# A change to a kernel

A Trainium2 kernel in Tile. Each change is traced through the code before it is run; then its result is given, and at the end why.

## The inputs

From the reference program:

~~~python
D_MODEL = 1024
BATCH = 1
SEQ = 2048
DEPTH = 1
D_INNER = 2 * D_MODEL
CONV_WIDTH = 4
EPS = 1e-6
LRU_WIDTH = D_INNER // 4
LRU_HEADS = 8
LRU_HEAD_DIM = LRU_WIDTH // LRU_HEADS
LRU_C = 8.0
HG_WIDTH = D_INNER // 4
HG_HEAD_DIM = 128
HG_HEADS = HG_WIDTH // HG_HEAD_DIM
HG_CHUNK = 64
SSD_WIDTH = D_INNER // 2
SSD_HEAD_DIM = 64
SSD_HEADS = SSD_WIDTH // SSD_HEAD_DIM
SSD_GROUPS = 2
SSD_STATE = 128
SSD_CHUNK = 128
SSD_CONV_DIM = SSD_WIDTH + 2 * SSD_GROUPS * SSD_STATE
SPLIT_SIZES = (LRU_WIDTH, LRU_WIDTH,
               HG_WIDTH, HG_WIDTH, HG_WIDTH, HG_WIDTH,
               SSD_WIDTH, SSD_CONV_DIM, SSD_HEADS)
N_IN = sum(SPLIT_SIZES)
kernel_name = "hybrid_rglru_hgrn2_ssd_parallel_heads"
_first_inputs = setup_inputs
_narrow_inputs = setup_inputs
~~~

The reference program's inputs, by name, type and shape:

~~~text
x: float32 [1, 2048, 1024]
c: float32 [1, 1024]
norm_w: float32 [1, 1024]
w_ada: float32 [1, 1024, 3072]
b_ada: float32 [1, 3072]
w_in: float32 [1, 1024, 5648]
lru_conv_w: float32 [1, 4, 512]
lru_conv_b: float32 [1, 512]
lru_wa: float32 [1, 8, 64, 64]
lru_ba: float32 [1, 8, 64]
lru_wx: float32 [1, 8, 64, 64]
lru_bx: float32 [1, 8, 64]
lru_lambda: float32 [1, 512]
hg_lb_logits: float32 [1, 512]
hg_norm_w: float32 [1, 512]
ssd_conv_w: float32 [1, 4, 1536]
ssd_conv_b: float32 [1, 1536]
ssd_dt_bias: float32 [1, 16]
ssd_a_log: float32 [1, 16]
ssd_d: float32 [1, 16]
ssd_norm_w: float32 [1, 1024]
w_out: float32 [1, 2048, 1024]
final_norm_w: float32 [1024]
~~~

## The kernel

This version passes the check below.

~~~python
from contextlib import ExitStack
import concourse.bass as bass
import concourse.tile as tile
from concourse import mybir
from concourse._compat import with_exitstack
F32 = mybir.dt.float32
F32R = mybir.dt.float32r
BF16 = mybir.dt.bfloat16
U8 = mybir.dt.uint8
AF = mybir.ActivationFunctionType
ALU = mybir.AluOpType
MUL, ADD, SUB, MAX, MIN = ALU.mult, ALU.add, ALU.subtract, ALU.max, ALU.min
PSUM = bass.MemoryType.PSUM
DRAM = bass.MemoryType.DRAM
P = 128
D = 1024
KT = D // P
T = 2048
TB = 512
NTB = T // TB
EPS = 1e-6
C_LX, C_LG, C_HQ, C_HF, C_HI, C_HG, C_SZ, C_SX, C_DT = (
    0, 512, 1024, 1536, 2048, 2560, 3072, 4096, 5632)
_COLS = {}
_n = 0
for _name, _w in (("norm_w", 8), ("b_shift", 8), ("b_scale", 8), ("c", 8),
                  ("lcw", 16), ("lcb", 4), ("lba", 4), ("lbx", 4), ("lam", 4),
                  ("hlb", 4), ("hnw", 4), ("scw", 48), ("scb", 12),
                  ("snw", 8), ("sd", 8)):
    _COLS[_name] = (_n, _w)
    _n += _w
NCOL = _n
NTMP = 34
NW = 8
@with_exitstack
def trunk(ctx, tc, x, w_ada, w_in, w_out, wa, wx, cols, rows, ident_in,
          tri_in, masks_in, onehot_in, out):
    nc = tc.nc
    V, S, G, PE = nc.vector, nc.scalar, nc.gpsimd, nc.tensor
    cpool = ctx.enter_context(tc.tile_pool(name="cpool", bufs=1))
    dpool = ctx.enter_context(tc.tile_pool(name="dpool", bufs=1, space=DRAM))
    ps_mm = ctx.enter_context(tc.tile_pool(name="ps_mm", bufs=3, space=PSUM))
    ps_sc = ctx.enter_context(tc.tile_pool(name="ps_sc", bufs=2, space=PSUM))
    ps_oy = ctx.enter_context(tc.tile_pool(name="ps_oy", bufs=1, space=PSUM))
    ps_ms = ctx.enter_context(tc.tile_pool(name="ps_ms", bufs=2, space=PSUM))
    def bank(pool, tag, name, shape=(P, TB)):
        return pool.tile(list(shape), F32, tag=tag, name=name)
    def act(o, i, f, **kw):
        S.activation(o, i, f, **kw)
    def tt(e, o, a, b, op):
        e.tensor_tensor(o, a, b, op=op)
    def stt(o, a, s, b, op0, op1):
        V.scalar_tensor_tensor(o, a, s, b, op0=op0, op1=op1)
    ident = cpool.tile([P, P], F32, name="ident")
    nc.sync.dma_start(ident, ident_in)
    col = cpool.tile([P, NCOL], F32, name="col")
    nc.sync.dma_start(col, cols)
    def cc(name, i=0, n=1):
        s = _COLS[name][0]
        return col[:, s + i:s + i + n]
    ones = cpool.tile([P, P], F32, name="ones")
    V.memset(ones, 1.0)
    tri = cpool.tile([P, P], F32, name="tri")
    maskd = cpool.tile([P, 32], F32, name="maskd")
    masks = cpool.tile([P, 5, 32], U8, name="masks")
    rowp = cpool.tile([P, 32], F32, name="rowp")
    ohf = cpool.tile([64, 8], F32, name="ohf")
    wab = cpool.tile([P, 2, 4, P], F32, name="wab")
    gsc = cpool.tile([P, 2, 8], F32, name="gsc")
    omlb = cpool.tile([P, 2, 4], F32, name="omlb")
    cpos = cpool.tile([P, 2, 4], F32, name="cpos")
    aneg = cpool.tile([P, 16], F32, name="aneg")
    cond = cpool.tile([P, 8], F32, name="cond")
    dhalf = cpool.tile([P, 8], F32, name="dhalf")
    halo = cpool.tile([P, 16, 3], F32, name="halo")
    lcar = cpool.tile([P, 4], F32, name="lcar")
    epsc = cpool.tile([P, 2], F32, name="epsc")
    ssq = cpool.tile([P, 3, 16], F32, name="ssq")
    rstd = cpool.tile([P, 3, 16], F32, name="rstd")
    yscr = [dpool.tile([4, P, 16, P], F32, name=f"yscr{i}") for i in range(NTB)]
    hp = ctx.enter_context(tc.tile_pool(name="hp", bufs=16))
    wp = ctx.enter_context(tc.tile_pool(name="wp", bufs=NW))
    tp = ctx.enter_context(tc.tile_pool(name="tp", bufs=2))
    ph1 = ExitStack()
    hpool = ph1.enter_context(tc.tile_pool(name="hpool", bufs=1))
    def tmp(name, shape=(P, TB), dt=F32, bufs=None):
        n = 1
        for d_ in shape[1:]:
            n *= d_
        if n * (2 if dt == BF16 else 4) >= 2048 and bufs is None:
            return tp.tile(list(shape), dt, tag="t", name=name, bufs=NTMP)
        kw = {} if bufs is None else {"bufs": bufs}
        return tp.tile(list(shape), dt, tag=name, name=name, **kw)
    def softplus(o, i, n):
        e = tmp("sp_e", (P, n), bufs=1)
        w = tmp("sp_w", (P, n), bufs=1)
        z = tmp("sp_z", (P, n), bufs=1)
        p = tmp("sp_p", (P, n), bufs=1)
        stt(e, i, -1.0, i, MUL, MIN)
        act(e, e, AF.Exp)
        V.tensor_scalar(w, e, 2.0, None, op0=ADD)
        V.reciprocal(w, w)
        tt(V, z, e, w, MUL)
        tt(V, w, z, z, MUL)
        ks = [1.0 / (2 * k + 1) for k in range(11)]
        V.tensor_scalar(p, w, ks[10], ks[9], op0=MUL, op1=ADD)
        for k in range(8, -1, -1):
            tt(V, p, p, w, MUL)
            V.tensor_scalar(p, p, ks[k], None, op0=ADD)
        stt(p, p, 2.0, z, MUL, MUL)
        stt(o, i, 0.0, p, MAX, ADD)
    def split(hi, lo, raw):
        act(hi, raw, AF.Copy)
        tt(G, lo, raw, hi, SUB)
    NOSYNC = mybir.DependencyInfo(mybir.DependencyClass.NoSync, mybir.DependencyReason.DATA)
    def after(ins, name):
        if name is not None:
            tc.add_manual_dep(ins.ins, name, NOSYNC, reason="slot")
    class Blocks:
        def __init__(self):
            self.todo, self.free, self.dep = [], NW, None
        def pump(self):
            while self.todo and self.todo[0].slots <= self.free:
                b = self.todo.pop(0)
                self.free -= b.slots
                b.load(self.dep)
        def retire(self, b, name):
            self.free += b.slots
            self.dep = name
            self.pump()
    blocks = Blocks()
    class WBlock:
        slots = 2
        def __init__(self, c0, uses):
            self.c0, self.uses = c0, uses
            blocks.todo.append(self)
        def load(self, dep):
            self.hl = [wp.tile([P, KT, P], F32R, tag="w", name="w") for _ in range(2)]
            for kh in range(2):
                raw = tmp("raw", (P, KT // 2, P))
                d_ = nc.sync.dma_start(raw, w_in[kh * 512:(kh + 1) * 512, self.c0:self.c0 + P]
                                       .rearrange("(k p) c -> p k c", p=P))
                after(d_, dep)
                ks = slice(4 * kh, 4 * kh + 4)
                split(self.hl[0][:, ks], self.hl[1][:, ks], raw)
        def used(self, name):
            self.uses -= 1
            if self.uses == 0:
                blocks.retire(self, name)
    class VBlock(WBlock):
        slots = 4
        def load(self, dep):
            p = self.c0
            self.vw = []
            rd = tmp("rawd", (P, KT, 8), bufs=1)
            d_ = nc.sync.dma_start(rd, w_in[:, C_DT + 8 * p:C_DT + 8 * p + 8].rearrange("(k p) c -> p k c", p=P))
            after(d_, dep)
            for kh in range(2):
                hi, lo = [wp.tile([P, KT // 2, 264], F32R, tag="w", name="vw") for _ in range(2)]
                for o in range(2):
                    c0 = C_HI + (2 * p + o) * P
                    raw = tmp("raw", (P, KT // 2, P))
                    d_ = nc.sync.dma_start(raw, w_in[kh * 512:(kh + 1) * 512, c0:c0 + P]
                                           .rearrange("(k p) c -> p k c", p=P))
                    after(d_, dep)
                    split(hi[:, :, o * P:(o + 1) * P], lo[:, :, o * P:(o + 1) * P], raw)
                split(hi[:, :, 256:264], lo[:, :, 256:264], rd[:, 4 * kh:4 * kh + 4])
                self.vw.append((hi, lo))
    def load_x(tb):
        r = []
        for i in range(4):
            r0 = tb * TB + i * P
            r.append([tmp("xt") for _ in range(2)])
            for n in range(2):
                nc.sync.dma_start(r[i][n], x[r0:r0 + P, n * TB:(n + 1) * TB])
        return r
    def norm_x(xs):
        st = tmp("xst", (P, 2, 4), bufs=1)
        for i in range(4):
            for n in range(2):
                sq = tmp("xsq", (P, TB), BF16, bufs=1)
                act(sq, xs[i][n], AF.Square, accum_out=st[:, n, i:i + 1])
        tt(V, st[:, 0], st[:, 0], st[:, 1], ADD)
        act(st[:, 0], st[:, 0], AF.Sqrt, scale=1.0 / D, bias=epsc[:, 0:1])
        V.reciprocal(st[:, 0], st[:, 0])
        for i in range(4):
            for n in range(2):
                V.tensor_scalar(xs[i][n], xs[i][n], st[:, 0, i:i + 1], None, op0=MUL)
    def h_tile(xs, k, dep=None):
        ht = hp.tile([P, 2, TB], F32R, tag="h", name="ht")
        ps = bank(ps_ms, "ms", "ps_xt")
        for i in range(4):
            d_ = PE.transpose(ps[:, i * P:(i + 1) * P], xs[i][k // 4][:, (k % 4) * P:(k % 4 + 1) * P], ident)
            after(d_, dep)
        hf = tmp("hf")
        act(hf, ps, AF.Identity, scale=gsc[:, 1, k:k + 1], bias=gsc[:, 0, k:k + 1])
        V.tensor_copy(ht[:, 0], hf)
        tt(G, ht[:, 1], hf, ht[:, 0], SUB)
        return ht
    PASSES = ((0, 0), (0, 1), (1, 0))
    def proj_mm(ps, b, ht, k):
        for n, (wl, hl) in enumerate(PASSES):
            d_ = PE.matmul(ps, b.hl[wl][:, k, :], ht[:, hl, :], start=(k == 0 and n == 0),
                           stop=(k == KT - 1 and n == 2))
        return d_.ins.name
    def v_mm(ps, b, ht, k, c):
        for n, (hl, wl) in enumerate(PASSES):
            d_ = PE.matmul(ps[:, 0:264], ht[:, hl, c * P:(c + 1) * P], b.vw[k // 4][wl][:, k % 4, :],
                           start=(k == 0 and n == 0), stop=(k == KT - 1 and n == 2))
        return d_.ins.name
    h_use = {}
    def p_proj(b, hts, name, done):
        st = {}
        def piece(k):
            if k == 0:
                st["ps"] = bank(ps_mm, "mm", name)
            u = proj_mm(st["ps"], b, hts[k], k)
            h_use[id(hts[k])] = u
            if k == KT - 1:
                done(st["ps"])
                b.used(u)
        return [lambda k=k: piece(k) for k in range(KT)]
    def p_v(b, hts, v, dtr, p):
        st = {}
        def piece(c, k0):
            if k0 == 0:
                st["ps"] = bank(ps_mm, "mm", "ps_v")
            for k in (k0, k0 + 1):
                u = v_mm(st["ps"], b, hts[k], k, c)
            if k0 == KT - 2:
                v_out(st["ps"], v, dtr, p, c)
                b.used(u)
        return [lambda c=c, k=k: piece(c, k) for c in range(4) for k in range(0, KT, 2)]
    def v_out(ps, v, dtr, p, c):
        act(v[0][:, c], ps[:, 0:P], AF.Copy)
        act(v[1][:, c], ps[:, P:2 * P], AF.Copy)
        V.tensor_copy(dtr[:, c, 8 * p:8 * p + 8], ps[:, 256:264])
    def weave(pieces, branches):
        n = sum(c for _, c in branches)
        F, done, i = len(pieces), 0, 0
        for gen, c in branches:
            m = 0
            for _ in gen:
                m += 1
                done += 1
                while i * n < done * F:
                    pieces[i]()
                    i += 1
            assert m == c, (gen.__name__, m, c)
        for j in range(i, F):
            pieces[j]()
    V.memset(epsc[:, 0:1], EPS)
    V.memset(epsc[:, 1:2], 4 * EPS)
    VBL, WBL = [], []
    xs = load_x(0)
    act(cond, cc("c", 0, 8), AF.Sigmoid)
    tt(V, cond, cond, cc("c", 0, 8), MUL)
    macc = tmp("macc")
    for half in range(2):
        for p in range(2):
            VBL.append(VBlock(p, 8))
            for h in (2 * p, 2 * p + 1):
                for c0 in (C_HF, C_HQ, C_HG):
                    WBL.append(WBlock(c0 + h * P, 2))
        for g in range(2):
            for n in range(2):
                WBL.append(WBlock(C_SX + 1024 + 256 * n + g * P, 2))
            for j in range(4):
                WBL.append(WBlock(C_SX + (4 * g + j) * P, 2))
                WBL.append(WBlock(C_SZ + (4 * g + j) * P, 2))
        for i in range(4):
            WBL.append(WBlock(C_LX + i * P, 2))
            WBL.append(WBlock(C_LG + i * P, 2))
    norm_x(xs)
    for j in range(4):
        ma = macc.rearrange("p (s c) -> p s c", s=2)
        for kh in range(2):
            for s in range(2):
                wt = hp.tile([P, 4, 256], F32, tag="h", name="wt")
                nc.sync.dma_start(wt, w_ada[kh * 512:(kh + 1) * 512, s * D + j * 256:s * D + (j + 1) * 256]
                                  .rearrange("(k p) c -> p k c", p=P))
                for k in range(4):
                    kk = 4 * kh + k
                    if kk == 0:
                        V.tensor_scalar(ma[:, s], wt[:, k], cond[:, 0:1], None, op0=MUL)
                    else:
                        stt(ma[:, s], wt[:, k], cond[:, kk:kk + 1], ma[:, s], MUL, ADD)
        if j == 0:
            blocks.pump()
        psm = bank(ps_ms, "ms", "psm")
        for i in range(4):
            PE.matmul(psm[:, i:i + 1], macc[:, i * P:(i + 1) * P], ones[:, 0:1], start=True, stop=True)
        js = slice(2 * j, 2 * j + 2)
        tt(V, gsc[:, 0, js], psm[:, 0:2], cc("b_shift", 2 * j, 2), ADD)
        tt(V, gsc[:, 1, js], psm[:, 2:4], cc("b_scale", 2 * j, 2), ADD)
        stt(gsc[:, 1, js], gsc[:, 1, js], 1.0, cc("norm_w", 2 * j, 2), ADD, MUL)
    nc.sync.dma_start(tri, tri_in)
    mf = tmp("mf", (P, 6, 32), bufs=1)
    nc.sync.dma_start(mf, masks_in)
    V.tensor_copy(maskd, mf[:, 0])
    V.tensor_copy(masks, mf[:, 1:6])
    nc.sync.dma_start(rowp, rows[0:1, 0:32].to_broadcast([P, 32]))
    nc.sync.dma_start(ohf, onehot_in)
    G.memset(wab, 0.0)
    G.memset(halo, 0.0)
    G.memset(lcar, 0.0)
    for gi, wsrc in ((0, wa), (1, wx)):
        for hh in range(2):
            nc.sync.dma_start(wab[hh * 64:(hh + 1) * 64, gi, :, hh * 64:(hh + 1) * 64],
                              wsrc.rearrange("(t two) i j -> two i t j", two=2)[hh])
    sel = hpool.tile([64, 8, P], F32R, name="sel")
    V.tensor_copy(sel, ohf.unsqueeze(2).to_broadcast([64, 8, P]))
    V.tensor_scalar(dhalf, cc("sd", 0, 8), 0.5, None, op0=MUL)
    e4 = tmp("e4", (P, 4), bufs=1)
    p4 = tmp("p4", (P, 4), bufs=1)
    cs4 = tmp("cs4", (P, 4), bufs=1)
    tt(V, e4, cc("hlb", 0, 4), cc("hlb", 0, 4), MAX)
    tt(V, e4, cc("hlb", 0, 4), e4, SUB)
    act(e4, e4, AF.Exp)
    V.reciprocal(p4, e4)
    tt(V, p4, e4, p4, MUL)
    V.tensor_copy(cs4, p4)
    tt(V, omlb[:, 0], cs4, p4, SUB)
    V.tensor_scalar(omlb[:, 1], omlb[:, 0], -1.0, 1.0, op0=MUL, op1=ADD)
    V.tensor_scalar(e4, cc("lam", 0, 4), -1.0, None, op0=MUL)
    softplus(cpos[:, 1], e4, 4)
    V.tensor_scalar(cpos[:, 1], cpos[:, 1], 8.0, None, op0=MUL)
    V.tensor_scalar(cpos[:, 0], cpos[:, 1], -1.0, None, op0=MUL)
    act(aneg, rowp[:, 16:32], AF.Exp)
    V.tensor_scalar(aneg, aneg, -1.0, None, op0=MUL)
    hst, sst = [], []
    for h in range(4):
        st = hpool.tile([P, P], F32, name=f"hst{h}")
        G.memset(st, 0.0)
        hst.append(st)
    for j in range(8):
        st = hpool.tile([P, P], F32, name=f"sst{j}")
        G.memset(st, 0.0)
        sst.append(st)
    ssb = []
    for i in range(2):
        st = hpool.tile([P, 4, P], F32, name=f"ssb{i}")
        G.memset(st, 0.0)
        ssb.append(st)
    def conv(ps, wi, wname, bname, i):
        raw = tmp("craw", (P, TB + 3))
        V.tensor_copy(raw[:, 0:3], halo[:, wi, :])
        act(raw[:, 3:], ps, AF.Copy)
        V.tensor_copy(halo[:, wi, :], raw[:, TB:TB + 3])
        a = tmp("cacc")
        V.tensor_scalar(a, raw[:, 0:TB], cc(wname, 4 * i), cc(bname, i), op0=MUL, op1=ADD)
        for k in (1, 2, 3):
            stt(a, raw[:, k:k + TB], cc(wname, 4 * i + k), a, MUL, ADD)
        return a, raw[:, 0:TB]
    def put_y(tb, kt, y):
        nc.scalar.dma_start(yscr[tb][:, :, kt, :].rearrange("t p n -> p t n"),
                          y.rearrange("p (t n) -> p t n", n=P))
    def stats(acc, fam, tb):
        yield
        pq = bank(ps_ms, "ms", "pq")
        for i in range(4):
            PE.matmul(pq[:, i:i + 1], acc[:, i * P:(i + 1) * P], ones[:, 0:1], start=True, stop=True)
        act(ssq[:, fam, 4 * tb:4 * tb + 4], pq[:, 0:4], AF.Copy)
        yield
    def hg_f(ps_f, h):
        f = tmp("hg_f")
        K = tmp("hg_k")
        act(f, ps_f, AF.Sigmoid)
        act(K, ps_f, AF.Sigmoid, scale=-1.0)
        V.tensor_scalar(f, f, omlb[:, 1, h:h + 1], omlb[:, 0, h:h + 1], op0=MUL, op1=ADD)
        return f, K
    def hg_q(ps_q, f, h):
        QQ = tmp("hg_q", (P, 2, TB), bufs=2)
        q = QQ[:, 0]
        act(q, ps_q, AF.Sigmoid)
        stt(q, q, omlb[:, 1, h:h + 1], ps_q, MUL, MUL)
        tt(G, QQ[:, 1], q, f, MUL)
        return QQ
    def hg_g(ps_g, h):
        gs = tmp("hg_g")
        act(gs, ps_g, AF.Sigmoid)
        stt(gs, gs, cc("hnw", h), ps_g, MUL, MUL)
        return gs
    def hgrn(h, tb, f, K, QQ, gs, v, acc, first):
        sc = ssb[tb % 2]
        sq = tmp("hg_sq", (P, 4, 32), bufs=2)
        pA = bank(ps_sc, "sc", "ps_sA", (P, 4, 4, 32))
        pB = bank(ps_sc, "sc", "ps_sB", (P, 4, 4, 32))
        pC = bank(ps_ms, "ms", "ps_sC", (P, 4, 64))
        Q = QQ[:, 1]
        for c in range(4):
            for r in range(4):
                o = slice(c * P + 32 * r, c * P + 32 * r + 32)
                PE.matmul(pA[32 * r:32 * r + 32, 0:2, c], K[:, o], QQ[:, :, o], start=True, stop=True)
        yield
        Tm = f
        for li in range(7):
            m = 1 << li
            nb = TB // (2 * m)
            if 1 <= li <= 4:
                pd = pA[:, li + 1] if li < 3 else pB[:, li - 3]
                for c in range(4):
                    for r in range(4):
                        o = slice(c * P + 32 * r, c * P + 32 * r + 32)
                        PE.matmul(pd[32 * r:32 * r + 32, c], K[:, o], Q[:, o], start=True, stop=True)
            elif li == 5:
                for c in range(4):
                    for r in (0, 2):
                        o = c * P + 32 * r
                        PE.matmul(pB[32 * r:32 * r + 32, 2, c], K[:, o:o + 32], Q[:, o + 32:o + 64],
                                  start=True, stop=True)
            elif li == 6:
                for c in range(4):
                    o = c * P
                    PE.matmul(pC[0:64, c], K[:, o:o + 64], Q[:, o + 64:o + P], start=True, stop=True)
            if li == 2:
                tt(V, sq, pA[:, 0], maskd.unsqueeze(1).to_broadcast([P, 4, 32]), MUL)
                for l in range(3):
                    V.copy_predicated(sq, masks[:, l, :].unsqueeze(1).to_broadcast([P, 4, 32]), pA[:, l + 1])
            elif li == 5:
                for l in range(2):
                    V.copy_predicated(sq, masks[:, l + 3, :].unsqueeze(1).to_broadcast([P, 4, 32]), pB[:, l])
                for r in range(4):
                    rr = slice(32 * r, 32 * r + 32)
                    V.tensor_copy(sc[rr, :, rr], sq[rr])
                for r in (0, 2):
                    act(sc[32 * r:32 * r + 32, :, 32 * r + 32:32 * r + 64], pB[32 * r:32 * r + 32, 2], AF.Copy)
            elif li == 6:
                act(sc[0:64, :, 64:P], pC[0:64], AF.Copy)
            if li > 0:
                yield
            Qv = Q.rearrange("p (b two m) -> p b two m", two=2, m=m)
            Kv = K.rearrange("p (b two m) -> p b two m", two=2, m=m)
            Tv = Tm.rearrange("p (b two) -> p b two", two=2)
            tt(V, Qv[:, :, 1, :], Qv[:, :, 1, :], Tv[:, :, 0:1].to_broadcast([P, nb, m]), MUL)
            tt(G, Kv[:, :, 0, :], Kv[:, :, 0, :], Tv[:, :, 1:2].to_broadcast([P, nb, m]), MUL)
            Tn = tmp(f"hg_t{li}", (P, nb), bufs=1)
            tt(V, Tn, Tv[:, :, 0], Tv[:, :, 1], MUL)
            Tm = Tn
        pk = bank(ps_ms, "ms", "ps_kt", (P, 4, P))
        for c in range(4):
            PE.transpose(pk[:, c], K[:, c * P:(c + 1) * P], ident)
        kt = tmp("hg_kt", (P, 4, P))
        act(kt, pk, AF.Copy)
        yield
        pkv = bank(ps_ms, "ms", "ps_kv", (P, 4, P))
        po = bank(ps_oy, "oy", "ps_o", (P, 4, P))
        for c in range(4):
            PE.matmul(pkv[:, c], kt[:, c], v[:, c], start=True, stop=True)
        yield
        st = hst[h]
        for c in range(4):
            PE.matmul(po[:, c], v[:, c], sc[:, c], start=True, stop=False)
            PE.matmul(po[:, c], st, Q[:, c * P:(c + 1) * P], start=False, stop=True)
            stt(st, st, Tm[:, c:c + 1], pkv[:, c], MUL, ADD)
            if c < 3:
                yield
        pof = po.rearrange("p c n -> p (c n)")
        if not first:
            act(f, pof, AF.Square)
            tt(G, acc, acc, f, ADD)
        else:
            act(acc, pof, AF.Square)
        tt(V, gs, pof, gs, MUL)
        put_y(tb, 4 + h, gs)
        yield
    def ssd_bc(g, tb, B2, C2, da, r):
        pt = bank(ps_ms, "ms", "ps_bt", (P, 4, P))
        for c in range(4):
            PE.transpose(pt[:, c], B2[:, c * P:(c + 1) * P], ident)
        bt = tmp("s_btok", (P, 4, P))
        act(bt, pt, AF.Copy)
        yield
        pg = bank(ps_ms, "ms", "ps_g", (P, 4, P))
        for c in range(4):
            PE.matmul(pg[:, c], B2[:, c * P:(c + 1) * P], C2[:, c * P:(c + 1) * P], start=True, stop=True)
        gm = tmp("s_gm", (P, 4, P))
        tt(V, gm, pg, tri.unsqueeze(1).to_broadcast([P, 4, P]), MUL)
        yield
        r[tb] = (bt, gm, C2, ssd_cr(g, tb, da))
        yield
    def ssd_dt(tb, dtr, r):
        xr = tmp("d_x", (P, 4, 16), bufs=1)
        tt(V, xr, dtr, rowp[:, 0:16].unsqueeze(1).to_broadcast([P, 4, 16]), ADD)
        dt = xr
        softplus(dt.rearrange("p c h -> p (c h)"), xr.rearrange("p c h -> p (c h)"), 64)
        da = tmp("d_a", (P, 4, 16))
        tt(V, da, dt, aneg.unsqueeze(1).to_broadcast([P, 4, 16]), MUL)
        dc = da
        pc = bank(ps_ms, "ms", "ps_cum", (P, 2, 64))
        PE.matmul(pc[:, 0], tri, dc.rearrange("p c h -> p (c h)"), start=True, stop=True)
        PE.matmul(pc[:, 1], ones, dc.rearrange("p c h -> p (c h)"), start=True, stop=True)
        d = tmp("d_all", (P, 4, 64))
        cum, dtp, ew, et = (d[:, i] for i in range(4))
        V.tensor_copy(cum, pc[:, 0])
        tt(V, ew, pc[:, 1], cum, SUB)
        act(ew, ew, AF.Exp)
        act(et, pc[:, 1], AF.Exp)
        V.tensor_scalar(dtp, dt.rearrange("p c h -> p (c h)"), 0.125, None, op0=MUL)
        r[tb] = (d, da)
        yield
    def ssd_cr(g, tb, da):
        dag = tmp("d_g", (P, 4, 64), bufs=1)
        G.memset(dag, 0.0)
        V.tensor_copy(dag[:, :, 0:8], da[:, :, 8 * g:8 * g + 8])
        V.tensor_copy(dag[:, :, 32:40], da[:, :, 8 * g:8 * g + 8])
        pr = bank(ps_ms, "ms", "ps_cr", (64, 4, P))
        for c in range(4):
            PE.matmul(pr[:, c], dag[:, c], tri, start=True, stop=True)
        cr = tmp("d_cr", (64, TB), F32R)
        prf = pr.rearrange("p c n -> p (c n)")
        V.tensor_copy(cr, prf)
        tt(V, cr[32:40], prf[32:40], cr[32:40], SUB)
        return cr
    def ssd_x(i, ps_x):
        a, t = conv(ps_x, 4 + i, "scw", "scb", i)
        act(t, a, AF.Tanh, scale=0.5)
        stt(a, t, 1.0, a, ADD, MUL)
        return a
    def ssd(g, j, tb, x2, z, bcg, d, acc, first):
        bt, gm, C2, cr = bcg
        i = 4 * g + j
        h0 = 2 * i
        cum, dtp, ew, et = (d[:, n].rearrange("p (c h) -> p c h", h=16) for n in range(4))
        px = bank(ps_ms, "ms", "ps_xtr", (P, 4, 2, 64))
        pxf = px.rearrange("p c h n -> p c (h n)")
        for c in range(4):
            PE.transpose(pxf[:, c], x2[:, c * P:(c + 1) * P], ident)
        Ms, Cs, pbs = [], [], []
        for hh in range(2):
            pb = bank(ps_sc, "sc", "ps_bcr", (P, 4, P))
            PE.matmul(pb.rearrange("p c n -> p (c n)"), sel[:, 2 * j + hh, :], cr, start=True, stop=True)
            pbs.append(pb)
        xdt = tmp("s_xdt", (P, 4, 2, 64))
        tt(V, xdt, px, dtp[:, :, h0:h0 + 2].unsqueeze(3).to_broadcast([P, 4, 2, 64]), MUL)
        xw = tmp("s_xw", (P, 4, 2, 64))
        tt(G, xw, xdt, ew[:, :, h0:h0 + 2].unsqueeze(3).to_broadcast([P, 4, 2, 64]), MUL)
        for hh in range(2):
            pb = pbs[hh]
            m = tmp("s_m", (P, 4, P))
            for c in range(4):
                V.tensor_scalar(m[:, c], pb[:, c], cum[:, c, h0 + hh:h0 + hh + 1], 0.0, op0=SUB, op1=MIN)
            ce = tmp("s_ce")
            act(ce, pb.rearrange("p c n -> p (c n)"), AF.Exp)
            act(m, m, AF.Exp)
            tt(V, m, m, gm, MUL)
            tt(G, ce, ce, C2, MUL)
            Ms.append(m)
            Cs.append(ce)
        yield
        yield
        pkv = bank(ps_ms, "ms", "ps_bx", (P, 4, 2, 64))
        for c in range(4):
            PE.matmul(pkv[:, c].rearrange("p h n -> p (h n)"), bt[:, c],
                      xw[:, c].rearrange("p h n -> p (h n)"), start=True, stop=True)
        yield
        py = bank(ps_oy, "oy", "ps_y", (P, 4, P))
        st = sst[i]
        for c in range(4):
            for hh in range(2):
                PE.matmul(py[64 * hh:64 * hh + 64, c], xdt[:, c, hh], Ms[hh][:, c], start=True, stop=False)
            for hh in range(2):
                PE.matmul(py[64 * hh:64 * hh + 64, c], st[:, 64 * hh:64 * hh + 64],
                          Cs[hh][:, c * P:(c + 1) * P], start=False, stop=True)
            for hh in range(2):
                stt(st[:, 64 * hh:64 * hh + 64], st[:, 64 * hh:64 * hh + 64],
                    et[:, c, h0 + hh:h0 + hh + 1], pkv[:, c, hh], MUL, ADD)
            if c < 3:
                yield
        y = x2
        stt(y, x2, dhalf[:, i:i + 1], py.rearrange("p c n -> p (c n)"), MUL, ADD)
        tt(G, y, y, z, MUL)
        if first:
            act(acc, y, AF.Square)
        else:
            act(z, y, AF.Square)
            tt(G, acc, acc, z, ADD)
        put_y(tb, 8 + i, y)
        yield
    def ssd_z(ps_z):
        z = tmp("s_z")
        act(z, ps_z, AF.Tanh, scale=0.5)
        stt(z, z, 1.0, ps_z, ADD, MUL)
        return z
    def lru_g(ps_g):
        gs = tmp("l_gs")
        act(gs, ps_g, AF.Sigmoid)
        tt(V, gs, gs, ps_g, MUL)
        return gs
    def lru(i, tbs, xa, gs):
        r, ig = {}, {}
        for tb in tbs:
            pr = bank(ps_sc, "sc", "ps_r")
            PE.matmul(pr, wab[:, 0, i, :], xa[tb][0], start=True, stop=True)
            pi = bank(ps_sc, "sc", "ps_i")
            PE.matmul(pi, wab[:, 1, i, :], xa[tb][0], start=True, stop=True)
            r[tb] = tmp("l_r")
            act(r[tb], pr, AF.Sigmoid, bias=cc("lba", i))
            ig[tb] = tmp("l_i")
            act(ig[tb], pi, AF.Sigmoid, bias=cc("lbx", i))
            tt(G, ig[tb], ig[tb], xa[tb][0], MUL)
            yield
        for tb in tbs:
            a, a2 = xa[tb]
            act(a, r[tb], AF.Exp, scale=cpos[:, 0, i:i + 1])
            act(r[tb], r[tb], AF.Tanh, scale=cpos[:, 1, i:i + 1])
            act(a2, a, AF.Square)
            stt(a2, a2, 1.0, r[tb], ADD, MUL)
            V.tensor_scalar(a2, a2, 1e-34, None, op0=MAX)
        yield
        for tb in tbs:
            a, a2 = xa[tb]
            act(a2, a2, AF.Sqrt)
            tt(G, a2, a2, ig[tb], MUL)
            V.tensor_tensor_scan(r[tb], a, a2, lcar[:, i:i + 1], op0=MUL, op1=ADD)
            V.tensor_copy(lcar[:, i:i + 1], r[tb][:, TB - 1:TB])
            tt(G, gs[tb], r[tb], gs[tb], MUL)
            put_y(tb, i, gs[tb])
        yield
    def gate_calc():
        gate = [tmp("gate") for _ in range(2)]
        for n in range(2):
            for k in range(KT):
                wt = tmp("wtg")
                nc.sync.dma_start(wt, w_ada[k * P:(k + 1) * P, 2 * D + n * TB:2 * D + (n + 1) * TB])
                if k == 0:
                    V.tensor_scalar(gate[n], wt, cond[:, 0:1], None, op0=MUL)
                else:
                    stt(gate[n], wt, cond[:, k:k + 1], gate[n], MUL, ADD)
            br = tmp("br")
            nc.sync.dma_start(br, rows[0:1, 32 + D + n * TB:32 + D + (n + 1) * TB].to_broadcast([P, TB]))
            pg = bank(ps_ms, "ms", "ps_gate")
            PE.matmul(pg, ones, gate[n], start=True, stop=True)
            tt(V, gate[n], pg, br, ADD)
        return gate
    def h_build(tb, xs, hts, dep):
        for k in range(KT):
            hts[k] = h_tile(xs, k, dep[k] if dep else None)
            yield
    HTS = {}
    vit, wit = iter(VBL), iter(WBL)
    pend = []
    tc_pe = tc.manual_schedule(engines={mybir.EngineType.PE})
    tc_pe.__enter__()
    def run(pieces, branches=()):
        weave(pieces, list(branches))
    xs_next = None
    for half in range(2):
        tbs = (2 * half, 2 * half + 1)
        dtr = {tb: tmp("dtr", (P, 4, 16)) for tb in tbs}
        acc = {tb: tmp("acc") for tb in tbs}
        dts = {}
        for p in range(2):
            vb = next(vit)
            vs = {tb: [tmp("hg_v", (P, 4, P)) for _ in range(2)] for tb in tbs}
            fq = {}
            wf, wq, wg = next(wit), next(wit), next(wit)
            def d_f(h, tb):
                return lambda ps: fq.__setitem__((h, tb), hg_f(ps, h))
            def d_q(h, tb):
                return lambda ps: fq.__setitem__((h, tb), fq[h, tb] + (hg_q(ps, fq[h, tb][0], h),))
            def d_g(h, tb):
                return lambda ps: fq.__setitem__((h, tb), fq[h, tb] + (hg_g(ps, h),))
            def pv(tb):
                return p_v(vb, HTS[tb], vs[tb], dtr[tb], p)
            def pf(w, h, tb):
                return p_proj(w, HTS[tb], "ps_f", d_f(h, tb))
            def pq_(w, h, tb):
                return p_proj(w, HTS[tb], "ps_q", d_q(h, tb))
            def pg(w, h, tb):
                return p_proj(w, HTS[tb], "ps_g", d_g(h, tb))
            h = 2 * p
            if half == 0 and p == 0:
                for tb in tbs:
                    HTS[tb] = [None] * KT
                    hb = h_build(tb, xs, HTS[tb], None)
                    next(hb)
                    pf0 = bank(ps_mm, "mm", "ps_f")
                    pq0 = bank(ps_mm, "mm", "ps_q")
                    pv0 = [bank(ps_sc, "sc", "ps_v") for _ in range(2)] + [bank(ps_oy, "oy", "ps_v"),
                                                                         bank(ps_mm, "mm", "ps_v")]
                    if tb == 0:
                        xs = load_x(1)
                        norm_x(xs)
                    for k in range(KT):
                        next(hb, None)
                        for c in range(4):
                            u = v_mm(pv0[c], vb, HTS[tb][k], k, c)
                        proj_mm(pf0, wf, HTS[tb][k], k)
                        u = proj_mm(pq0, wq, HTS[tb][k], k)
                    for c in range(4):
                        v_out(pv0[c], vs[tb], dtr[tb], p, c)
                        vb.used(u)
                    d_f(0, tb)(pf0)
                    wf.used(u)
                    d_q(0, tb)(pq0)
                    wq.used(u)
                run(pg(wg, h, 0) + pg(wg, h, 1))
            else:
                ps_ = pv(tbs[0])
                if p == 0:
                    brs = pend + [(h_build(tbs[1], xs_next, HTS[tbs[1]], hdep[tbs[1]]), 8)]
                    run(ps_, brs)
                    pend = []
                    ps_ = pv(tbs[1])
                else:
                    ps_ += pv(tbs[1])
                for w, f in ((wf, pf), (wq, pq_), (wg, pg)):
                    for tb in tbs:
                        ps_ += f(w, h, tb)
                run(ps_, pend)
            pend = [(hgrn(h, tb, *fq[h, tb], vs[tb][0], acc[tb], h == 0), 13) for tb in tbs]
            h += 1
            ps_ = []
            for f in (pf, pq_, pg):
                w = next(wit)
                for tb in tbs:
                    ps_ += f(w, h, tb)
            if p == 1:
                pend += [(ssd_dt(tb, dtr[tb], dts), 1) for tb in tbs]
            run(ps_, pend)
            pend = [(hgrn(h, tb, *fq[h, tb], vs[tb][1], acc[tb], False), 13) for tb in tbs]
        pend += [(stats(acc[tb], 0, tb), 2) for tb in tbs]
        for g in range(2):
            bc, bcg, ps_ = {}, {}, []
            for n in range(2):
                w = next(wit)
                for tb in tbs:
                    ps_ += p_proj(w, HTS[tb], "ps_bc",
                                  lambda ps, n=n, tb=tb: bc.__setitem__((n, tb), ssd_x(8 + 2 * n + g, ps)))
            run(ps_, pend)
            pend = [(ssd_bc(g, tb, bc[0, tb], bc[1, tb], dts[tb][1], bcg), 3) for tb in tbs]
            acc = {tb: tmp("acc") for tb in tbs}
            for j in range(4):
                xz, ps_ = {}, []
                w = next(wit)
                for tb in tbs:
                    ps_ += p_proj(w, HTS[tb], "ps_x",
                                  lambda ps, tb=tb, xz=xz, i=4 * g + j: xz.__setitem__((0, tb), ssd_x(i, ps)))
                w = next(wit)
                for tb in tbs:
                    ps_ += p_proj(w, HTS[tb], "ps_z", lambda ps, tb=tb, xz=xz: xz.__setitem__((1, tb), ssd_z(ps)))
                run(ps_, pend)
                pend = [(ssd(g, j, tb, xz[0, tb], xz[1, tb], bcg[tb], dts[tb][0], acc[tb], j == 0), 7)
                        for tb in tbs]
            pend += [(stats(acc[tb], 1 + g, tb), 2) for tb in tbs]
        hdep = {}
        for i in range(4):
            xa, gs = {}, {}
            wx_, wg = next(wit), next(wit)
            def px(tb):
                return p_proj(wx_, HTS[tb], "ps_lx", lambda ps: xa.__setitem__(tb, conv(ps, i, "lcw", "lcb", i)))
            def pgl(tb):
                return p_proj(wg, HTS[tb], "ps_lg", lambda ps: gs.__setitem__(tb, lru_g(ps)))
            if i < 3:
                run(px(tbs[0]) + px(tbs[1]) + pgl(tbs[0]) + pgl(tbs[1]), pend)
            else:
                run(px(tbs[0]) + pgl(tbs[0]), pend)
                hb = []
                if half == 0:
                    xs_ = load_x(2)
                    norm_x(xs_)
                    HTS[2], HTS[3] = [None] * KT, [None] * KT
                    hb = [(h_build(2, xs_, HTS[2], [h_use[id(t_)] for t_ in HTS[0]]), 8)]
                else:
                    gate = gate_calc()
                run(px(tbs[1]) + pgl(tbs[1]), hb)
                for n in range(2):
                    hdep[tbs[n] + 2] = [h_use[id(t_)] for t_ in HTS[tbs[n]]]
                if half == 0:
                    xs_next = load_x(3)
                    norm_x(xs_next)
            pend = [(lru(i, tbs, xa, gs), 4)]
    ph1.close()
    act(rstd[:, 0, :], ssq[:, 0, :], AF.Sqrt, scale=1.0 / 512, bias=epsc[:, 0:1])
    act(rstd[:, 1:3, :], ssq[:, 1:3, :], AF.Sqrt, scale=1.0 / 512, bias=epsc[:, 1:2])
    V.reciprocal(rstd, rstd)
    fw = [tmp("fw") for _ in range(2)]
    for n in range(2):
        nc.sync.dma_start(fw[n], rows[0:1, 32 + n * TB:32 + (n + 1) * TB].to_broadcast([P, TB]))
    op = ctx.enter_context(tc.tile_pool(name="op", bufs=3))
    wts = {}
    for n, k in enumerate((4, 5, 6, 7, 8, 9, 10, 11, 12, 13, 14, 15, 0, 1, 2, 3)):
        dep = None
        w = []
        for hl in range(2):
            m = 2 * n + hl
            if m < 8:
                dep = blocks.dep if n > 1 else None
                t_ = wp.tile([P, D], F32R, tag="w", name="wo")
            elif m < 24:
                dep = hdep[4 + (m - 8) // 8][min(m - 8, 15) % 8]
                t_ = hp.tile([P, D], F32R, tag="h", name="wo")
            elif m < 27:
                t_ = op.tile([P, D], F32R, tag="wo", name="wo")
            else:
                t_ = None
            w.append([t_[:, 0:TB], t_[:, TB:D]] if t_ is not None else [tmp("wo", (P, TB), F32R) for _ in range(2)])
        for nn in range(2):
            hi, lo = w[0][nn], w[1][nn]
            raw = tmp("rawo")
            d_ = nc.sync.dma_start(raw, w_out[k * P:(k + 1) * P, nn * TB:(nn + 1) * TB])
            after(d_, dep)
            if k >= 8:
                act(hi, raw, AF.Copy, scale=cc("snw", k - 8))
                stt(lo, raw, cc("snw", k - 8), hi, MUL, SUB)
            else:
                split(hi, lo, raw)
        wts[k] = w
    NG = 3
    six = [(ps_mm, "mm")] * 3 + [(ps_ms, "ms")] * 2 + [(ps_oy, "oy")]
    btags = six + [(ps_sc, "sc")] * 2
    bi = [0]
    tiles = list(range(T // P))
    groups = [tiles[:NG]] + [[t] for t in tiles[NG:]]
    FAMS = (1, 2, 3, 0)
    units = [(gi, f) for gi in range(len(groups)) for f in FAMS]
    yys, oos = {}, {}
    def fetch(u):
        gi, fam = units[u]
        for t in groups[gi]:
            yr = tmp("yr", (P, 4, P))
            nc.sync.dma_start(yr, yscr[t // 4][t % 4, :, 4 * fam:4 * fam + 4, :])
            yy = [tmp("yy", (P, 4, P), F32R) for _ in range(2)]
            split(yy[0], yy[1], yr)
            yys[u, t] = yy
    def unit(u):
        gi, fam = units[u]
        grp = groups[gi]
        cyc = six if gi == 0 else btags
        pss = {}
        def mm(k4, t, n):
            if k4 == 0:
                pool, tag = cyc[bi[0] % len(cyc)]
                bi[0] += 1
                pss[t, n] = bank(pool, tag, "po")
            for i, (yl, wl) in enumerate(PASSES):
                PE.matmul(pss[t, n], yys[u, t][yl][:, k4, :], wts[4 * fam + k4][wl][n],
                          start=(k4 == 0 and i == 0), stop=(k4 == 3 and i == 2))
            if k4 < 3:
                return
            if fam == FAMS[0]:
                if t not in oos:
                    oos[t] = [tmp("o") for _ in range(2)]
            on, ps = oos[t][n], pss[t, n]
            if fam == 1:
                act(on, ps, AF.Copy, scale=rstd[:, 0, t:t + 1])
            elif fam == 0:
                tt(V, on, ps, on, ADD)
            else:
                stt(on, ps, rstd[:, fam - 1, t:t + 1], on, MUL, ADD)
        if len(grp) > 1:
            r = [lambda k4=k4, t=t, n=n: mm(k4, t, n) for k4 in range(4) for t in grp for n in range(2)]
        else:
            r = [lambda k4=k4, t=grp[0], n=n: mm(k4, t, n) for n in range(2) for k4 in range(4)]
        return r
    def finish(t):
        ss = tmp("ss", (P, 2))
        for n in range(2):
            xr = tmp("xr")
            nc.sync.dma_start(xr, x[t * P:(t + 1) * P, n * TB:(n + 1) * TB])
            o = oos[t][n]
            tt(G, o, o, gate[n], MUL)
            tt(V, o, o, xr, ADD)
            act(xr, o, AF.Square, accum_out=ss[:, n:n + 1])
        tt(V, ss[:, 0:1], ss[:, 0:1], ss[:, 1:2], ADD)
        act(ss[:, 0:1], ss[:, 0:1], AF.Sqrt, scale=1.0 / D, bias=epsc[:, 0:1])
        V.reciprocal(ss[:, 0:1], ss[:, 0:1])
        for n in range(2):
            o = oos[t][n]
            stt(o, o, ss[:, 0:1], fw[n], MUL, MUL)
            nc.gpsimd.dma_start(out[t * P:(t + 1) * P, n * TB:(n + 1) * TB], o)
    fetch(0)
    for u in range(len(units)):
        if u + 1 < len(units):
            fetch(u + 1)
        pcs = unit(u)
        if u == 0:
            weave(pcs, pend)
            pend = []
        else:
            for f in pcs:
                f()
        if units[u][1] == FAMS[-1]:
            for t in groups[units[u][0]]:
                finish(t)
    tc_pe.__exit__(None, None, None)
_INS = ["x", "w_ada", "w_in", "w_out", "wa", "wx", "cols", "rows", "ident", "tri", "masks", "onehot"]
def _arrays(inp):
    import numpy as np
    g = {k: np.asarray(v) for k, v in inp.items()}
    def colmaj(v):
        return np.ascontiguousarray(v.reshape(-1, P).T)
    def taps(w):
        k, n = w.shape
        return w.reshape(k, n // P, P).transpose(2, 1, 0).reshape(P, -1)
    b = g["b_ada"][0]
    parts = dict(norm_w=colmaj(g["norm_w"][0]), b_shift=colmaj(b[0:D]), b_scale=colmaj(b[D:2 * D]),
                 c=colmaj(g["c"][0]), lcw=taps(g["lru_conv_w"][0]), lcb=colmaj(g["lru_conv_b"][0]),
                 lba=colmaj(g["lru_ba"][0].reshape(-1)), lbx=colmaj(g["lru_bx"][0].reshape(-1)),
                 lam=colmaj(g["lru_lambda"][0]), hlb=colmaj(g["hg_lb_logits"][0]),
                 hnw=colmaj(g["hg_norm_w"][0]), scw=taps(g["ssd_conv_w"][0]),
                 scb=colmaj(g["ssd_conv_b"][0]), snw=colmaj(g["ssd_norm_w"][0]),
                 sd=colmaj(np.repeat(g["ssd_d"][0], 64)))
    cols = np.concatenate([parts[n] for n in _COLS], axis=1)
    rows = np.concatenate([g["ssd_dt_bias"][0], g["ssd_a_log"][0], g["final_norm_w"], b[2 * D:]])[None]
    i = np.arange(P)
    masks = np.zeros((P, 6, 32), np.float32)
    s_, t_ = (i % 32)[:, None], np.arange(32)[None, :]
    masks[:, 0, :] = s_ == t_
    for li in range(5):
        m = 1 << li
        masks[:, li + 1, :] = ((t_ // m) % 2 == 1) & (s_ // m == t_ // m - 1)
    onehot = np.zeros((64, 8), np.float32)
    onehot[np.arange(8), np.arange(8)] = 1.0
    onehot[32 + np.arange(8), np.arange(8)] = 1.0
    r = dict(x=g["x"][0], w_ada=g["w_ada"][0], w_in=g["w_in"][0], w_out=g["w_out"][0],
             wa=g["lru_wa"][0], wx=g["lru_wx"][0], cols=cols, rows=rows,
             ident=np.eye(P, dtype=np.float32),
             tri=(i[:, None] <= i[None, :]).astype(np.float32), masks=masks, onehot=onehot)
    return {k: np.ascontiguousarray(v) for k, v in r.items()}
def build(arrays):
    import concourse.bacc as bacc
    nc = bacc.Bacc("TRN2", target_bir_lowering=False, num_devices=1)
    args = [nc.dram_tensor(f"in_{n}", arrays[n].shape, mybir.dt.from_np(arrays[n].dtype),
                           kind="ExternalInput").ap() for n in _INS]
    out = nc.dram_tensor("out_0", (T, D), F32, kind="ExternalOutput").ap()
    with tile.TileContext(nc, schedule_with_timeline_sim=True) as tc:
        trunk(tc, *args, out)
    return nc
def kernel(**inputs):
    from concourse.bass_utils import run_bass_kernel_spmd
    arrays = _arrays(inputs)
    nc = build(arrays)
    r = run_bass_kernel_spmd(nc, [{f"in_{n}": arrays[n] for n in _INS}], core_ids=[0])
    return r.results[0]["out_0"].reshape(1, T, D)
~~~

## The check

Each version is built for the chip and then run in the instruction-level simulator with its race detector on. The run must end, and the outputs must be finite and agree with the reference within bounds. A version can fail by a data race, a semaphore race, a deadlock, NaN or inf, wrong values, a read of memory that it has not written, or a refusal by the build. The simulator fills memory that was never written with NaN and refuses most reads of bytes that still belong to an earlier tile. Tile gives a tile its slot at its first write; tiles of one tag take their slots in the order in which the code first writes them, while other ready work may be reordered; a deadlock over slots is found when the kernel is built.

## Change 1, to the kernel above

~~~diff
--- before.py
+++ after.py
@@ -129,6 +129,34 @@
             self.dep = name
             self.pump()
     blocks = Blocks()
+    wts = {}
+    class OBlock:
+        slots = 2
+        def __init__(self, k, pool=None, tag=None, dep=None):
+            self.k, self.pool, self.tag = k, pool, tag
+            if pool is wp:
+                blocks.todo.append(self)
+            else:
+                self.load(dep)
+        def load(self, dep):
+            k, w = self.k, []
+            for hl in range(2):
+                if self.pool is not None:
+                    t_ = self.pool.tile([P, D], F32R, tag=self.tag, name="wo")
+                    w.append([t_[:, 0:TB], t_[:, TB:D]])
+                else:
+                    w.append([tmp("wo", (P, TB), F32R) for _ in range(2)])
+            for nn in range(2):
+                hi, lo = w[0][nn], w[1][nn]
+                raw = tmp("rawo")
+                d_ = nc.sync.dma_start(raw, w_out[k * P:(k + 1) * P, nn * TB:(nn + 1) * TB])
+                after(d_, dep)
+                if k >= 8:
+                    act(hi, raw, AF.Copy, scale=cc("snw", k - 8))
+                    stt(lo, raw, cc("snw", k - 8), hi, MUL, SUB)
+                else:
+                    split(hi, lo, raw)
+            wts[k] = w
     class WBlock:
         slots = 2
         def __init__(self, c0, uses):
@@ -271,6 +299,8 @@
         for i in range(4):
             WBL.append(WBlock(C_LX + i * P, 2))
             WBL.append(WBlock(C_LG + i * P, 2))
+    for k in (4, 5, 10, 11):
+        OBlock(k, wp, "w")
     norm_x(xs)
     for j in range(4):
         ma = macc.rearrange("p (s c) -> p s c", s=2)
@@ -517,11 +547,11 @@
         act(t, a, AF.Tanh, scale=0.5)
         stt(a, t, 1.0, a, ADD, MUL)
         return a
-    def ssd(g, j, tb, x2, z, bcg, d, acc, first):
-        bt, gm, C2, cr = bcg
+    def ssd_a(g, j, tb, x2, bcg, d, r):
+        bt, gm, C2, cr = bcg[tb]
         i = 4 * g + j
         h0 = 2 * i
-        cum, dtp, ew, et = (d[:, n].rearrange("p (c h) -> p c h", h=16) for n in range(4))
+        cum, dtp, ew = (d[:, n].rearrange("p (c h) -> p c h", h=16) for n in range(3))
         px = bank(ps_ms, "ms", "ps_xtr", (P, 4, 2, 64))
         pxf = px.rearrange("p c h n -> p c (h n)")
         for c in range(4):
@@ -547,8 +577,14 @@
             tt(G, ce, ce, C2, MUL)
             Ms.append(m)
             Cs.append(ce)
-        yield
-        yield
+        r[tb] = (xdt, xw, Ms, Cs)
+        yield
+    def ssd_b(g, j, tb, x2, z, bcg, d, acc, first, r):
+        bt = bcg[tb][0]
+        i = 4 * g + j
+        h0 = 2 * i
+        et = d[:, 3].rearrange("p (c h) -> p c h", h=16)
+        xdt, xw, Ms, Cs = r[tb]
         pkv = bank(ps_ms, "ms", "ps_bx", (P, 4, 2, 64))
         for c in range(4):
             PE.matmul(pkv[:, c].rearrange("p h n -> p (h n)"), bt[:, c],
@@ -617,22 +653,30 @@
             tt(G, gs[tb], r[tb], gs[tb], MUL)
             put_y(tb, i, gs[tb])
         yield
-    def gate_calc():
-        gate = [tmp("gate") for _ in range(2)]
+    gate = []
+    def gate_calc(n):
+        gt = tmp("gate")
+        gate.append(gt)
+        for k in range(KT):
+            wt = tmp("wtg")
+            nc.sync.dma_start(wt, w_ada[k * P:(k + 1) * P, 2 * D + n * TB:2 * D + (n + 1) * TB])
+            if k == 0:
+                V.tensor_scalar(gt, wt, cond[:, 0:1], None, op0=MUL)
+            else:
+                stt(gt, wt, cond[:, k:k + 1], gt, MUL, ADD)
+            if k % 2 == 1:
+                yield
+    def gate_rows():
         for n in range(2):
-            for k in range(KT):
-                wt = tmp("wtg")
-                nc.sync.dma_start(wt, w_ada[k * P:(k + 1) * P, 2 * D + n * TB:2 * D + (n + 1) * TB])
-                if k == 0:
-                    V.tensor_scalar(gate[n], wt, cond[:, 0:1], None, op0=MUL)
-                else:
-                    stt(gate[n], wt, cond[:, k:k + 1], gate[n], MUL, ADD)
             br = tmp("br")
             nc.sync.dma_start(br, rows[0:1, 32 + D + n * TB:32 + D + (n + 1) * TB].to_broadcast([P, TB]))
-            pg = bank(ps_ms, "ms", "ps_gate")
+            pg = bank(ps_sc, "sc", "ps_gate")
             PE.matmul(pg, ones, gate[n], start=True, stop=True)
             tt(V, gate[n], pg, br, ADD)
-        return gate
+        yield
+    def gap(n):
+        for _ in range(n):
+            yield
     def h_build(tb, xs, hts, dep):
         for k in range(KT):
             hts[k] = h_tile(xs, k, dep[k] if dep else None)
@@ -741,8 +785,11 @@
                 for tb in tbs:
                     ps_ += p_proj(w, HTS[tb], "ps_z", lambda ps, tb=tb, xz=xz: xz.__setitem__((1, tb), ssd_z(ps)))
                 run(ps_, pend)
-                pend = [(ssd(g, j, tb, xz[0, tb], xz[1, tb], bcg[tb], dts[tb][0], acc[tb], j == 0), 7)
-                        for tb in tbs]
+                sr = {}
+                pend = [(ssd_a(g, j, tb, xz[0, tb], bcg, dts[tb][0], sr), 1) for tb in tbs]
+                pend += [(gap(1), 1)]
+                pend += [(ssd_b(g, j, tb, xz[0, tb], xz[1, tb], bcg, dts[tb][0], acc[tb], j == 0, sr), 5)
+                         for tb in tbs]
             pend += [(stats(acc[tb], 1 + g, tb), 2) for tb in tbs]
         hdep = {}
         for i in range(4):
@@ -752,24 +799,27 @@
                 return p_proj(wx_, HTS[tb], "ps_lx", lambda ps: xa.__setitem__(tb, conv(ps, i, "lcw", "lcb", i)))
             def pgl(tb):
                 return p_proj(wg, HTS[tb], "ps_lg", lambda ps: gs.__setitem__(tb, lru_g(ps)))
+            if i == 2 and half == 0:
+                xs_ = load_x(2)
+                norm_x(xs_)
+            if i in (1, 2) and half == 1:
+                pend += [(gate_calc(i - 1), 4)]
             if i < 3:
                 run(px(tbs[0]) + px(tbs[1]) + pgl(tbs[0]) + pgl(tbs[1]), pend)
             else:
                 run(px(tbs[0]) + pgl(tbs[0]), pend)
                 hb = []
                 if half == 0:
-                    xs_ = load_x(2)
-                    norm_x(xs_)
+                    xs_next = load_x(3)
+                    norm_x(xs_next)
                     HTS[2], HTS[3] = [None] * KT, [None] * KT
                     hb = [(h_build(2, xs_, HTS[2], [h_use[id(t_)] for t_ in HTS[0]]), 8)]
                 else:
-                    gate = gate_calc()
+                    for k in (6, 7, 8, 9):
+                        OBlock(k, hp, "h", h_use[id(HTS[2][2 * (k - 6) + 1])])
                 run(px(tbs[1]) + pgl(tbs[1]), hb)
                 for n in range(2):
                     hdep[tbs[n] + 2] = [h_use[id(t_)] for t_ in HTS[tbs[n]]]
-                if half == 0:
-                    xs_next = load_x(3)
-                    norm_x(xs_next)
             pend = [(lru(i, tbs, xa, gs), 4)]
     ph1.close()
     act(rstd[:, 0, :], ssq[:, 0, :], AF.Sqrt, scale=1.0 / 512, bias=epsc[:, 0:1])
@@ -778,35 +828,12 @@
     fw = [tmp("fw") for _ in range(2)]
     for n in range(2):
         nc.sync.dma_start(fw[n], rows[0:1, 32 + n * TB:32 + (n + 1) * TB].to_broadcast([P, TB]))
-    op = ctx.enter_context(tc.tile_pool(name="op", bufs=3))
-    wts = {}
-    for n, k in enumerate((4, 5, 6, 7, 8, 9, 10, 11, 12, 13, 14, 15, 0, 1, 2, 3)):
-        dep = None
-        w = []
-        for hl in range(2):
-            m = 2 * n + hl
-            if m < 8:
-                dep = blocks.dep if n > 1 else None
-                t_ = wp.tile([P, D], F32R, tag="w", name="wo")
-            elif m < 24:
-                dep = hdep[4 + (m - 8) // 8][min(m - 8, 15) % 8]
-                t_ = hp.tile([P, D], F32R, tag="h", name="wo")
-            elif m < 27:
-                t_ = op.tile([P, D], F32R, tag="wo", name="wo")
-            else:
-                t_ = None
-            w.append([t_[:, 0:TB], t_[:, TB:D]] if t_ is not None else [tmp("wo", (P, TB), F32R) for _ in range(2)])
-        for nn in range(2):
-            hi, lo = w[0][nn], w[1][nn]
-            raw = tmp("rawo")
-            d_ = nc.sync.dma_start(raw, w_out[k * P:(k + 1) * P, nn * TB:(nn + 1) * TB])
-            after(d_, dep)
-            if k >= 8:
-                act(hi, raw, AF.Copy, scale=cc("snw", k - 8))
-                stt(lo, raw, cc("snw", k - 8), hi, MUL, SUB)
-            else:
-                split(hi, lo, raw)
-        wts[k] = w
+    op = ctx.enter_context(tc.tile_pool(name="op", bufs=2))
+    for k in (12, 13, 14, 15):
+        OBlock(k, hp, "h", h_use[id(HTS[3][2 * (k - 12) + 1])])
+    OBlock(0, op, "wo")
+    for k in (1, 2, 3):
+        OBlock(k)
     NG = 3
     six = [(ps_mm, "mm")] * 3 + [(ps_ms, "ms")] * 2 + [(ps_oy, "oy")]
     btags = six + [(ps_sc, "sc")] * 2
@@ -878,6 +905,8 @@
         if u == 0:
             weave(pcs, pend)
             pend = []
+        elif u == 1:
+            weave(pcs, [(gate_rows(), 1)])
         else:
             for f in pcs:
                 f()
~~~

### Trace

1. Hunks, in order.
- H1: `wts` moves up; new `OBlock` loads one `w_out` row block as hi/lo into pool `wp`, `hp`, `op`, or tag "t".
- H2: four OBlocks (k=4,5,10,11) join `blocks.todo` after all W/V blocks, tag "w" (NW=8).
- H3/H4: `ssd` splits into `ssd_a` (banks "ms", "sc"; tiles xdt, xw, m, ce) and `ssd_b` (banks "ms", "oy").
- H5: `gate_calc(n)` becomes a generator; `gate_rows` uses "sc"; new `gap`.
- H6: pend order becomes a(tb0), a(tb1), gap, b(tb0), b(tb1).
- H7: `load_x(2)` moves to i==2, `load_x(3)` moves before `h_build(2)`; gate generators at half 1; OBlocks 6..9 go into "h".
- H8: `op` bufs 3→2; OBlocks 12..15 into "h", 0 into `op`, 1..3 into tag "t".
- H9: `gate_rows` woven into unit 1.

2. Yield counts against `assert m == c`. Old `ssd`: 2+1+3+1=7. `ssd_a` has one yield. `ssd_b` has one after pkv, three for `c < 3`, one last: 5. `gate_calc` yields at k=1,3,5,7: 4. `gate_rows`: 1. All match. `r[tb]` is set by `ssd_a` before `ssd_b` starts, as `weave` exhausts generators in list order. `bcg[tb]` is read inside the generator, after `ssd_bc` ran in the j=0 `run`.

3. Tag "w". The OBlocks load through `retire`→`pump` as the last four WBlocks (LX2, LG2, LX3, LG3 of half 1) retire, 2 slots each. LG3 retires at the last piece of `run(px(tbs[1]) + pgl(tbs[1]), hb)`, so `wts[11]` exists before `unit`. Size: [P,1024] F32R is 4096 B, under the 4×264×4=4224 B slot. All 16 keys are filled: 4,5,10,11; 6–9; 12–15; 0; 1–3.

4. Tag "h", 16 slots. OBlocks 6..9 take 8 tiles after `run(px(tbs[0]) + pgl(tbs[0]), pend)`, which holds the last readers of HTS[2]. OBlocks 12..15 follow the last readers of HTS[3]. `h_use` is already set for these ids. No cycle arises here. `op` holds two 4096 B tiles in 2 slots.

5. Gate. `gate[0]`, `gate[1]` are written at i=1,2 of half 1. `gate_rows` finishes them at u=1; the first reader, `finish`, comes after u=3. Group 0 cycles through `six`, which has no "sc", and `lru` has released "sc" in unit 0. Each `pg` is read by `tt(V, gate[n], pg, br, ADD)` at once. The operands are the former ones.

6. Tag "t" has NTMP=34 slots, for every `tmp` of at least 2048 B with `bufs=None`. Does the peak pass 34? `dtr` and `da` (256 B) and `d` (1024 B) take their own tags with 2 buffers; `cr` (64×512 F32R, 2048 B) is "t".

7. SSD peak, run for step j+1 with pend of step j. Long-lived: bt, gm, C2, cr ×2 = 8; acc ×2 = 2; x2, z ×2 = 4; total 14. `ssd_a` makes xdt, xw, m×2, ce×2 = 6 per tb, and now both sets live: 26. The run has 32 pieces over 13 yields; the two `ssd_a` finish by piece 5. Piece 7 adds craw and cacc (28; craw frees within `ssd_x`). Weight loads start only at retires (pieces 15, 31), two raws each. `ssd_b(tb0)` ends at yield 8, near piece 20, freeing 8. At piece 15: 26+1+2+2=31 at most. For j=3 of g=0 the BC run is alike. Under 34.

8. Half 0, i=2. `load_x(2)` adds 8 xt. Live from lru(1): xa pairs 4 (a and craw, since `raw[:, 0:TB]` is returned), gs 2; total 14. The run adds r, ig 4 and new xa 4, gs 2, raws 2: 26. Fine.

9. Half 0, i=3. After the first run lru(2) is done. Live: xs_ 8, xa[tb0] 2, gs 1 = 11. `load_x(3)` adds 8: 19. The second run adds hf, xa 2, gs 1, raws. `blocks.todo` now holds half-1 blocks; their raws are transient. Peak about 27. In half 1, p=0: xs_next 8, lru(3) 6+4, acc 2 (written late), vs up to 4, hf: under 30, and this state matches the timing of `xs_next` that `h_build(3)` needs. `norm_x` uses `xst` bufs=1, released after its scalar multiplies, before the next call.

10. Output phase. Persistent "t" tiles: gate 2, fw 2. Old layout: m=27..31 went to tmp, 5×2 = 10 tiles. New: k=1,2,3, each 2×2 = 4 tiles: 12. Persistent rises from 14 to 16. Now add the rest in code order. lru(3) still pending: xa 4, gs 2 = 6 → 22. `fetch(0)`: 3 tiles × yy 2 = 6 → 28, with yr transient. `fetch(1)`: 6 more → 34, each yr needing a slot as well.

11. `fetch(1)` slot by slot. t=0: yr (29), yy0, yy1 (31), yr frees (30). t=1: 33, then 32. t=2: yr 33, yy0 34, yy1 needs a 35th while yr and yy0 are both read by `tt(G, lo, raw, hi, SUB)`. What can free? fw and gate wait for `finish`; wo for unit 3; yy of unit 0 are read by k4=0..3 matmuls, which need no "t" slot. But PE order is fixed by `manual_schedule`, and unit 0 is woven with lru.

12. The weave: 24 pieces, 4 yields. First lru segment: PE `pr`, `pi` for tb2; `r`, `ig` need "t" slots; then 6 pieces (k4=0). Second: `pr`, `pi` for tb3 need both "sc" slots, which free only once `act(r[tb], pr…)` and `act(ig[tb], pi…)` of tb2 have run. Those are first writes of "t" tiles, coded after the yy1 of step 11, and tiles of one tag are first written in code order. So yy1(t=2) waits for a slot; unit-0 yy free only after k4=3 matmuls; these sit on PE behind `pr`(tb3); that waits for "sc"; that waits for `r`(tb2); which waits behind yy1. The xa and gs tiles free only after lru finishes, also behind.

13. Cross-check with the passing code. Persistent 14 + 6 + 6 = 26; `fetch(1)` peaks at 33, ends at 32. r, ig of tb2 make 34; r of tb3 needs a 35th. There, `pr`/`pi` of tb3 have run and nothing later on PE needs "sc" in group 0, so the matmuls through k4=3 for t=0, n=0 run; its evacuation needs `o`, which is stuck, but n=1 has its own bank among six. yy(t=0) frees and progress resumes. The count thus agrees with NTMP=34 leaving the old code exactly enough: with 2 more tiles, even the step for r(tb2) fails.

14. Recheck of the 22. acc tiles were released by `stats` at i=0; bt after the last `ssd_b`, gm, C2, cr after the last `ssd_a`; wtg and rawo are transient; br has not been made. xa holds a and craw per tb, gs one per tb. The count stands at 35 needed against 34.

15. Weighing. SSD and half-0 peaks stay within 34; slots in "w", "h", "op" close; the `op` pool shrinks by 4 KiB. The cycle of step 12 follows from code order and fixed PE order, on every schedule. It is expected to be reported as a slot deadlock at build.

Verdict before the run: it deadlocks (chance of passing: 10 in 100).

### Result

The version deadlocked.

~~~text
DeadlockException: Deadlock detected!
Tile ps_r_13526 (needed by I-13527, InstMatmult from kernel.py::630) is waiting for a slot of tag 'sc' of pool 'ps_sc' (bufs=2); all of that tag's slots are held by ps_i_13495, ps_r_13493.
Tile yy_13490 (needed by I-13492, InstTensorTensor from kernel.py::51) is waiting for a slot of tag 't' of pool 'tp' (bufs=34); all of that tag's slots are held by cacc_13183, cacc_13307, craw_13179, craw_13303, fw_13364, fw_13365, gate_12836, gate_13045, l_gs_13235, l_gs_13347, wo_13421, wo_13422, wo_13423, wo_13424, wo_13433, wo_13434, wo_13435, wo_13436, wo_13445, wo_13446, wo_13447, wo_13448, yr_13487, yy_13459, yy_13460, yy_13465, yy_13466, yy_13471, yy_13472, yy_13477, yy_13478, yy_13483, yy_13484, yy_13489.
If the tiles on a line above must be live at the same time, raise bufs= for their tag or give some of them another tag.
  line 963, in kernel: nc = build(arrays)
  line 957, in build: with tile.TileContext(nc, schedule_with_timeline_sim=True) as tc:
~~~

## Trying a fix

Steps 10 to 12 found this fault. The message's 34 holders include 12 `wo` tiles; yy_13490 waits for a slot, ps_r_13526 for "sc". The passing code put 10 there: `bufs=2` and `OBlock(k)` for k=1 added two, so a third `op` tile must return.

~~~diff
--- before.py
+++ after.py
@@ -142,5 +142,5 @@
             k, w = self.k, []
             for hl in range(2):
-                if self.pool is not None:
+                if self.pool is not None and (k != 1 or hl == 0):
                     t_ = self.pool.tile([P, D], F32R, tag=self.tag, name="wo")
                     w.append([t_[:, 0:TB], t_[:, TB:D]])
@@ -829,9 +829,10 @@
     for n in range(2):
         nc.sync.dma_start(fw[n], rows[0:1, 32 + n * TB:32 + (n + 1) * TB].to_broadcast([P, TB]))
-    op = ctx.enter_context(tc.tile_pool(name="op", bufs=2))
+    op = ctx.enter_context(tc.tile_pool(name="op", bufs=3))
     for k in (12, 13, 14, 15):
         OBlock(k, hp, "h", h_use[id(HTS[3][2 * (k - 12) + 1])])
-    OBlock(0, op, "wo")
-    for k in (1, 2, 3):
+    for k in (0, 1):
+        OBlock(k, op, "wo")
+    for k in (2, 3):
         OBlock(k)
     NG = 3
~~~

Persistent "t" tiles return to 14, so `fetch(1)` peaks at 33 and `r`, `ig` of tb2 make 34, as in the passing code. `gate_rows` is new: 14 + 6 `o` + 12 `yy` + 2 `br` is exactly 34, which fits. Three `op` tiles take 12288 bytes after `hpool` frees 14336. The tight count, and any fault in the moved loads behind it, are the risk. Chance of passing: 84 in 100.

The patched version passed the check.

The run confirms that the third `op` tile ends the deadlock; it does not test the counts 33 and 34 singly, and the patched version was not run on a chip. The patch cures the fault for the check. It gives up the smaller `op` pool, whose space `hpool` had freed. "must return" is too strong: `wts` 0 to 3 are first read at u=3, so later loads of k=1 to 3 are another possible fix.

## Why change 1 failed

The deciding rule is the check's: tiles of one tag are first written in the order in which the code writes them, so a later tile cannot pass one that waits for a slot. PE order is fixed by `manual_schedule`. Before the change, tag "t" had room for the first `l_r` and `l_i` after `fetch(1)`. Their writes read out both "sc" banks, so PE could go on to the matmuls that release the `yy` of unit 0.

On a chip. The build stops while the instructions are being ordered, so no program exists and nothing reaches a chip.

The trace in hindsight. Steps 10 to 12 decided it, and they hold: their count of 35 needed against 34 and the cycle through "sc" are what the build reported. Step 13's account of how the earlier kernel escapes fits the pass of the patched version, which has the same 14 persistent tiles, though no run shows that schedule in detail. The patched version keeps the `ssd_a`/`ssd_b` split and the early `load_x`, so the peaks of steps 7 to 9 cause no deadlock, though no run prints their counts.

To carry over. When a change moves long-lived tiles into a shared tag or loads them earlier, count the tag's live tiles in code order at the prefetch peak, including input and both outputs of a split, and check whether the instructions that release those tiles sit behind one that waits, directly or through a slot of another tag as with "sc" here, for the first write of a later tile of that tag.
